# A change to a kernel

A Trainium2 kernel in Tile. Each change is traced through the code before it is run; then its result is given, and at the end why.

## The inputs

From the reference program:

~~~python
D_MODEL = 1024
BATCH = 1
SEQ = 2048
DEPTH = 1
HEAD_DIM = 64
NA_HEADS = 8
NA_WIDTH = NA_HEADS * HEAD_DIM
GRID_W = 64
NA_ROWS_MAX = 8
NA_COLS = 16
SW_HEADS = 8
SW_KV_HEADS = 2
SW_GROUP = SW_HEADS // SW_KV_HEADS
SW_WIDTH = SW_HEADS * HEAD_DIM
SW_KV_WIDTH = SW_KV_HEADS * HEAD_DIM
SW_WINDOW = 128
SW_BLOCK = 128
MIX_WIDTH = NA_WIDTH + SW_WIDTH
IN_WIDTH = 3 * NA_WIDTH + SW_WIDTH + 2 * SW_KV_WIDTH
D_FF = 2816
CONV_W = 3
ROPE_THETA = 10000.0
EPS = 1e-6
NEG = -1e30
kernel_name = "hybrid_natten_swa_convffn_block"
_drawn_inputs = setup_inputs
def setup_inputs(seed: int = 0) -> dict:
    key = jax.random.key(seed)
    ks = jax.random.split(key, 20)
    L, D = DEPTH, D_MODEL
    def nrm(k, shape, scale):
        return jax.random.normal(k, shape, jnp.float32) * scale
    return {
        "x": nrm(ks[0], (BATCH, SEQ, D), 1.0),
        "c": nrm(ks[1], (BATCH, D), 1.0),
        "w_ada": nrm(ks[2], (L, D, 6 * D), 0.5 * D ** -0.5),
        "b_ada": nrm(ks[3], (L, 6 * D), 0.02),
        "g_attn": 1.0 + nrm(ks[4], (L, D), 0.02),
        "w_in": nrm(ks[5], (L, D, IN_WIDTH), D ** -0.5),
        "na_rpb": nrm(ks[6], (L, NA_HEADS, 2 * NA_ROWS_MAX - 1, 2 * NA_COLS - 1), 0.1),
        "sw_sink": nrm(ks[7], (L, SW_HEADS), 0.5),
        "g_na_out": 1.0 + nrm(ks[8], (L, NA_WIDTH), 0.02),
        "g_sw_out": 1.0 + nrm(ks[9], (L, SW_WIDTH), 0.02),
        "w_out": nrm(ks[10], (L, MIX_WIDTH, D), MIX_WIDTH ** -0.5),
        "g_ffn": 1.0 + nrm(ks[11], (L, D), 0.02),
        "w_up": nrm(ks[12], (L, D, 2 * D_FF), D ** -0.5),
        "conv_w": nrm(ks[13], (L, CONV_W, D_FF), CONV_W ** -0.5),
        "conv_b": nrm(ks[14], (L, D_FF), 0.02),
        "w_down": nrm(ks[15], (L, D_FF, D), D_FF ** -0.5),
        "g_final": 1.0 + nrm(ks[16], (D,), 0.02),
    }
def setup_inputs(seed=0):
    import zlib
    import numpy as np
    out = dict(_drawn_inputs(seed))
    spreads = {}
    factors = {'g_attn': 8.0,
     'na_rpb': 5.609,
     'sw_sink': 8.0,
     'g_na_out': 25.826,
     'g_sw_out': 24.909,
     'g_ffn': 8.0,
     'conv_b': 23.152,
     'g_final': 8.188}
    for name, (base, spread) in spreads.items():
        noise = np.random.default_rng([zlib.crc32(name.encode()), seed]).standard_normal(out[name].shape)
        drawn = base * np.exp(spread * noise) if base else spread * noise
        out[name] = __import__('jax').numpy.asarray(drawn.astype(out[name].dtype))
    for name, factor in factors.items():
        out[name] = (out[name] * factor).astype(out[name].dtype)
    return out
~~~

## The kernel

This version passes the check below. Parts that the changes do not touch are left out, as marked.

~~~python
from contextlib import ExitStack
import concourse.bass as bass
import concourse.tile as tile
from concourse import mybir
from concourse._compat import with_exitstack
F32 = mybir.dt.float32
F32R = mybir.dt.float32r
I32 = mybir.dt.int32
AF = mybir.ActivationFunctionType
ALU = mybir.AluOpType
P = 128
S = 2048
D = 1024
KC = D // P
NT = S // P
NG = S // 512
HD = 64
NAH = 8
GW = 64
FF = 2816
NF = FF // P
# ... lines 22 to 30 left out
NR = 23
# ... lines 32 to 61 left out
):
    nc = tc.nc
    PSUM = bass.MemoryType.PSUM
    DRAM = bass.MemoryType.DRAM
    V, A, G, T = nc.vector, nc.scalar, nc.gpsimd, nc.tensor
    cp = ctx.enter_context(tc.tile_pool(name="cp", bufs=1))
    dp = ctx.enter_context(tc.tile_pool(name="dp", bufs=1, space=DRAM))
    uid = [0]
    def nm(s):
        uid[0] += 1
        return f"{s}_{uid[0]}"
    banks = {}
    def open_banks(ph, **counts):
        banks.clear()
        for use, n in counts.items():
            banks[use] = ph.enter_context(
                tc.tile_pool(name=nm("bank_" + use), bufs=n, space=PSUM, reuse_waits="tile")
            )
    def bank(use):
        return banks[use].tile([P, 512], F32, tag=use, name=nm(use))
    def mm_tile():
        return bank("mm")
    def tr_tile():
        return bank("tr")
    def sb_pool(ph, name, bufs=1, side=None):
# ... lines 87 to 98 stand in the diff
        for (ah, al), (bh, bl) in pairs:
            for lhsT, rhs in ((ah, bh), (ah, bl), (al, bh)):
# ... lines 101 to 145 stand in the diff
    nav = dp.tile([S, NAH * P], F32, tag="nav", name="nav")
    swq = dp.tile([NT, 2, HD, 2, 512], F32, tag="swq", name="swq")
    swk = dp.tile([HD, 2, 2, S], F32, tag="swk", name="swk")
    swv = dp.tile([S, 2 * P], F32, tag="swv", name="swv")
# ... lines 150 to 191 stand in the diff
        ap = sb_pool(ph, "ap", 2)
# ... lines 193 to 210 stand in the diff
                        "(k p) n -> p k n", p=P
# ... lines 212 to 236 stand in the diff
            T.matmul(p, ones, acc, start=True, stop=True)
            bb = ep.tile([P, 512], F32, tag="ada_b", name=nm("ada_b"), bufs=1)
            dma(bb, b_ada[0:1, jb * 512 : (jb + 1) * 512].broadcast_to([P, 512]))
# ... lines 240 to 259 stand in the diff
                V.tensor_tensor(lo, src, f(hi), op=ALU.subtract)
            else:
                V.scalar_tensor_tensor(lo, src, scale, f(hi), op0=ALU.mult, op1=ALU.subtract)
        def proj_T(gs, ws, dst, scale, blocked=False):
            for g in gs:
                hi, lo = hT[g]
                if blocked:
                    hi, lo = (t.rearrange("p k (i c j) -> p k c i j", c=4, j=16)[:, :, :, ::-1, :] for t in (hi, lo))
                for j in range(4):
                    ps = mm_tile()
                    js = slice(j * P, (j + 1) * P)
                    mm3(ps, 512, [((ws[k][0][:, js], ws[k][1][:, js]), (hi[:, k], lo[:, k])) for k in range(KC)])
                    e = ap.tile([P, 2, 512], F32R, tag="ev", name=nm("ev"))
                    split_out(ps, e[:, 0, :], e[:, 1, :], scale)
                    dma(
                        dst[:, j * P : (j + 1) * P, g * 512 : (g + 1) * 512].rearrange("l r t -> r l t"), e
                    )
        def proj_tile(n, ws, ncol):
            hi, lo = hT[n // 4]
            ts = slice((n % 4) * P, (n % 4 + 1) * P)
# ... lines 280 to 285 stand in the diff
                e = ap.tile([P, NAH, 2, HD], F32R, tag="ev", name=nm("ev"))
                pv = ps.rearrange("p (h d) -> p h d", d=HD)
                split_out(pv, e[:, :, 0, :], e[:, :, 1, :], 1.0)
                dst = nav.rearrange("(r c y) e -> r y c e", c=GW, y=4)
                dma(dst[n // 2, 2 * (n % 2) : 2 * (n % 2) + 2], e.rearrange("p h l d -> p (h l d)"))
        def rope(ps, n, nh):
            t = ps[:, : nh * HD].rearrange("p (h t e) -> p h t e", t=2, e=32)
            cos = rope_t[:, n, 0:32].unsqueeze(1).unsqueeze(1).broadcast_to([P, nh, 2, 32])
            ssn = rope_t[:, n, 32:96].rearrange("p (t e) -> p t e", t=2).unsqueeze(1).broadcast_to([P, nh, 2, 32])
            a = ap.tile([P, 512], F32, tag="ro_a", name=nm("ro_a"), bufs=1)
            b = ap.tile([P, 512], F32, tag="ro_b", name=nm("ro_b"), bufs=1)
            av = a[:, : nh * HD].rearrange("p (h t e) -> p h t e", t=2, e=32)
            bv = b[:, : nh * HD].rearrange("p (h t e) -> p h t e", t=2, e=32)
            V.tensor_tensor(av, t, cos, op=ALU.mult)
            V.tensor_tensor(bv, t[:, :, ::-1, :], ssn, op=ALU.mult)
            r = ap.tile([P, 512], F32, tag="ro_r", name=nm("ro_r"), bufs=3)
            G.tensor_tensor(r[:, : nh * HD], a[:, : nh * HD], b[:, : nh * HD], op=ALU.add)
            return r
        def swq_out(n, r):
            p = tr_tile()
            for j in range(4):
                T.transpose(p[:, j * P : (j + 1) * P], r[:, j * P : (j + 1) * P], ident)
            e = ap.tile([P, 2, 512], F32R, tag="ev", name=nm("ev"))
# ... lines 309 to 323 left out
                e = ap.tile([P, 2, 512], F32R, tag="ev", name=nm("ev"))
# ... lines 325 to 327 left out
        def proj_swkv(gs, ws, swq_last):
            last = []
            for n in range(4 * gs[0], 4 * gs[-1] + 4):
                if n % 4 == 0:
                    pk = tr_tile()
                ps = proj_tile(n, ws, 256)
# ... lines 334 to 340 left out
                if len(last) > 2:
                    swk_out(*last.pop(0))
            for u in last:
                swk_out(*u)
        def na_tables():
            raw = hps[1].tile([P, NR, 32], F32, tag="hhi", name="tb_raw")
            V.memset(raw, 0.0)
            for j in range(16):
                dma(raw[j : 112 + j + 1 : 16, 4:19, :], rpb[:, :, 15 - j : 47 - j])
            for i, dd in enumerate((b1u, b1i)):
                m = hps[1].tile([P, TLEN], F32, tag="hlo", name=nm("tb_m"))
                dma(m, k_namask[i])
                for s in range(3):
                    w = CW[s]
                    x0 = 8 if s == 0 else 0
                    seg = m[:, COFF[s] : COFF[s] + NR * w].rearrange("p (r x) -> p r x", x=w)
                    V.scalar_tensor_tensor(
# ... lines 358 to 387 stand in the diff
            proj_v(gs, load_w(1024, 512))
            if half == 1:
# ... lines 390 to 399 stand in the diff
    sw = {}
    def sw_begin():
        sw["mask"] = mask = kp_.tile([P, 3 * P], F32, tag="mask", name="mask", bufs=1)
        dma(mask, k_swmask)
        sw["sk"] = sk = kp_.tile([P, 8], F32, tag="sk", name="sk", bufs=1)
        dma(sk, sw_sink.broadcast_to([P, 8]))
        sw["nsk"] = nsk = kp_.tile([P, 8], F32, tag="nsk", name="nsk", bufs=1)
        V.tensor_scalar(nsk, sk, -1.0, None, op0=ALU.mult)
        sw["vsw"] = vsw = kp_.tile([P, NT, 2 * P], F32R, tag="vsw", name="vsw", bufs=1)
        for i in range(4):
            dma(vsw[:, 4 * i : 4 * i + 4, :], swv[i * 512 : (i + 1) * 512, :].rearrange("(n p) e -> p n e", p=P))
    def sw_load(n):
        j0, j1 = max(n - 1, 0), min(n + 2, NT)
# ... lines 413 to 415 left out
        kw = kp_.tile([P, 2, 2, 3 * P], F32R, tag="kw", name=nm("kw"))
        for i in range(2):
            dma(
                kw[i * HD : (i + 1) * HD, :, :, :nk],
# ... lines 420 to 426 left out
    with ExitStack() as ph:
        open_banks(ph, mm=2, po=2, tr=3, bk=1)
# ... lines 429 to 431 left out
        ep = sb_pool(ph, "ep_b", 3, side="right")
# ... lines 433 to 441 left out
        def load_tab(h, s):
            tb, w = tabs[s], CW[s]
            def src(t, ni, row, n):
# ... lines 445 to 466 left out
        def load_unit(h, cb, qk):
            w = COLS[cb]
            vt = ep.tile([P, 8, P], F32R, tag="vt", name=nm("vt"), bufs=3)
            src = nav[:, h * P : (h + 1) * P].rearrange("(r k) d -> k r d", k=4 * GW)
# ... lines 471 to 478 left out
        def na_scores(u, b):
            cb, (ta, kh, kl) = u["cb"], u["qk"]
            w = COLS[cb]
            ps = mm_tile()
# ... lines 483 to 500 left out
        def na_exp(u, b):
# ... lines 502 to 504 left out
            A.activation(
                pe[:, :n].rearrange("p (r c y) -> p r y c", c=w, y=4),
                u["st", b][:, :n].rearrange("p (r y c) -> p r y c", c=w, y=4), AF.Exp, bias=u["nmx"][:, b : b + 1], scale=-1.0,
                accum_out=u["sums"][:, b : b + 1],
# ... lines 509 to 516 left out
        def na_part(u, b, low):
            kp = 4 * COLS[u["cb"]]
            nch = ROWS[b] // 4
            hi, lo = (u[t][:kp, 4 * b : 4 * b + nch, :] for t in ("pth", "ptl"))
            src = u["tr", b][:kp, : nch * P].rearrange("p (k q) -> p k q", q=P)
# ... lines 522 to 572 left out
        engines = {getattr(mybir.EngineType, e) for e in ("PE", "DVE", "Activation", "SP")}
        def at(k):
            return (units[k // 4], k % 4) if 0 <= k < nblk else None
        with tc.manual_schedule(engines=engines):
            for i in range(nblk + 12):
# ... lines 578 to 611 left out
                    na_part(*at(i - 5), low=True)
                for step in range(4):
                    k = i - 11 - step
                    if k >= 0 and k % 4 == 0 and k < nblk:
                        na_out(units[k // 4], step)
                        if step == 3 and k // 4 % 8 == 7:
                            cs = slice(k // 32 * P, (k // 32 + 1) * P)
                            dma(nao[:, :, cs].rearrange("n p e -> p n e"), onat[:, :, cs])
    ss1 = cp.tile([P, NT], F32, tag="ss1", name="ss1")
    with ExitStack() as ph:
# ... lines 622 to 635 stand in the diff
                A.copy(hi, raw)
                G.tensor_tensor(lo, raw, f(hi), op=ALU.subtract)
            else:
                A.activation(hi, raw, AF.Copy, scale=gc)
                V.scalar_tensor_tensor(lo, raw, gc, f(hi), op0=ALU.mult, op1=ALU.subtract)
        def sw_scores(u, hd):
            nk = u["nj"] * P
            m0 = (u["j0"] - (u["n"] - 1)) * P
            ps = mm_tile()
            for i in range(2):
                T.matmul(
                    ps[:, :nk], u["ta"][:, hd % 2, hd // 2, :], u["kw"][:, hd // 4, i, :nk],
# ... lines 648 to 650 left out
            V.tensor_tensor_reduce(
                st[:, :nk], ps[:, :nk], sw["mask"][:, m0 : m0 + nk], 1.0, sw["nsk"][:, hd : hd + 1],
                ALU.add, ALU.min, u["nmx"][:, hd : hd + 1],
            )
            pe = sp.tile([P, 3 * P], F32, tag="pe", name=nm("pe"), bufs=4)
            A.activation(
                pe[:, :nk], st[:, :nk], AF.Exp, bias=u["nmx"][:, hd : hd + 1], scale=-1.0,
                accum_out=u["sums"][:, hd : hd + 1],
            )
            u["pe", hd] = pe
        def sw_probs(u, hd):
# ... lines 662 to 671 left out
            hi, lo = (t[:, :nj, e * P : (e + 1) * P] for t in u["pt"][g])
            src = tr[:, : nj * P].rearrange("p (k q) -> p k q", q=P)
# ... lines 674 to 699 left out
        def mix_part(u, i, src):
# ... lines 701 to 704 left out
            hi, lo = (t[:, 4 * i : 4 * i + 4, :] for t in u["mix"])
            A.copy(hi, trv)
            V.tensor_tensor(lo, trv, f(hi), op=ALU.subtract)
        def unit_rows(src, dst, ss):
            junk = lq.tile([P, 512], mybir.dt.bfloat16, tag="junk", name=nm("junk"), bufs=1)
# ... lines 710 to 712 left out
        def na_mix(u):
# ... lines 714 to 719 left out
            ss = sp.tile([P, 1], F32, tag="ss", name=nm("ss"))
# ... lines 721 to 725 left out
        def sw_norm(u):
# ... lines 727 to 732 left out
            on = lp.tile([P, 512], F32, tag="on", name=nm("on"))
            G.tensor_tensor(
                on.rearrange("p (h d) -> p h d", d=HD), osw.rearrange("p (h d) -> p h d", d=HD),
                es.unsqueeze(2).broadcast_to([P, 8, HD]), op=ALU.mult,
            )
            ss = sp.tile([P, 1], F32, tag="ss", name=nm("ss"))
            unit_rows(on, on, ss)
            u["on"] = on
        def out_proj(u, q):
            n, hf = u["n"], q // 4
            cs = slice(hf * 512, (hf + 1) * 512)
            mh, ml = u["mix"]
            if q == 0:
                u["xt"] = lq.tile([P, D], F32, tag="xt", name=nm("xt"))
                dma(u["xt"], xs[n * P : (n + 1) * P, :])
            if q % 4 == 0:
                u["ps"] = bank("op")
            ps, xt = u["ps"], u["xt"]
            for k in (2 * (q % 4), 2 * (q % 4) + 1):
                for i, (a, b) in enumerate(((mh, woh), (mh, wol), (ml, woh))):
                    T.matmul(ps, a[:, k, :], b[:, k, cs], start=(k == 0 and i == 0), stop=(k == 7 and i == 2))
# ... lines 754 to 762 stand in the diff
            for i in range(8 * NT + 20):
                if i < 8 * NT:
                    if i % 8 == 0 and 0 < i < 8 * NT - 8:
                        tl.append(sw_load(i // 8 + 1))
                    sw_scores(tl[i // 8], i % 8)
                if i < 8:
                    load_wout(i)
                k = i - 20
                if k >= 0:
                    out_proj(tl[k // 8], k % 8)
                k = i - 2
                if 0 <= k < 8 * NT:
                    sw_probs(tl[k // 8], k % 8)
                for g in range(2):
                    for lag, fn in ((7, sw_values), (8, sw_out)):
                        k = i - lag - 4 * g
                        if k % 8 == 0 and 0 <= k // 8 < NT:
                            fn(tl[k // 8], g)
                for lag, fn in ((9, na_mix), (12, sw_norm), (16, na_turned)):
                    k = i - lag
                    if k % 8 == 0 and 0 <= k // 8 < NT:
                        fn(tl[k // 8])
                k = i - 19
                if k % 8 == 0 and 0 <= k // 8 < NT:
                    mix_part(tl[k // 8], 1, tl[k // 8]["on"])
    kph.close()
    with ExitStack() as ph:
        open_banks(ph, mm=5, tr=3)
        hp0 = sb_pool(ph, "hp0", 1, side="right")
        lpr = sb_pool(ph, "lpr", 2, side="right")
        lp = sb_pool(ph, "lp2", 4)
        wp = sb_pool(ph, "wp2", 3)
        hpm = sb_pool(ph, "hpm")
        cvp = sb_pool(ph, "cvp", 2)
        h2 = []
        def turn(g, hp, xt):
# ... lines 799 to 814 stand in the diff
            wh, wl = w
# ... lines 816 to 827 stand in the diff
            for g in range(NG):
                gc = cvp.tile([P, 512], F32, tag="gc", name=nm("gc"))
                o = g * 512
                V.tensor_scalar(gc, gt[:, o : o + 512], cols_b[:, fc : fc + 1], None, op0=ALU.mult)
                for i in (1, 2):
                    V.scalar_tensor_tensor(
                        gc, gt[:, o + i : o + i + 512], cols_b[:, i * NF + fc : i * NF + fc + 1], gc,
                        op0=ALU.mult, op1=ALU.add,
                    )
                A.activation(gc, gc, AF.Silu, bias=cols_b[:, 3 * NF + fc : 3 * NF + fc + 1])
                ps = up(wv, g)
# ... lines 839 to 866 stand in the diff
                for g in range(NG):
                    gates(w2, g)
            for i in range(2):
                up_value(f0 + i, w2[i][1])
    with ExitStack() as ph:
        open_banks(ph, mm=8)
        wpe = sb_pool(ph, "wpe", 8, side="right")
        rp = sb_pool(ph, "rp", 3, side="right")
        fpe = sb_pool(ph, "fpe", 1)
        wpb = sb_pool(ph, "wpb", 6)
        fpl = sb_pool(ph, "fpl", 3)
        lp = sb_pool(ph, "lp3", 2)
        wpa = sb_pool(ph, "wpa", 10)
        cq = lp
        gate_f = cq.tile([P, D], F32, tag="gate_f", name="gate_f", bufs=1)
        dma(gate_f, gate_f_row.broadcast_to([P, D]))
        gfin = cq.tile([P, D], F32, tag="gfin", name="gfin", bufs=1)
        dma(gfin, g_final.rearrange("(o d) -> o d", o=1).broadcast_to([P, D]))
        ss2 = cq.tile([P, 2, NT], F32, tag="ss2", name="ss2", bufs=1)
        for hf in range(2):
            cs = slice(hf * 512, (hf + 1) * 512)
            ws = []
            for k in range(NF):
                raw = rp.tile([P, 512], F32, tag="dn_raw", name=nm("dn_raw"))
                dma(raw, w_down2[k * P : (k + 1) * P, cs])
                i = (hf * NF + k) % 24
                wp = wpe if i < 8 else wpa if i < 18 else wpb
                wh = wp.tile([P, 512], F32R, tag="dw_h", name=nm("dw_h"))
                wl = wp.tile([P, 512], F32R, tag="dw_l", name=nm("dw_l"))
                A.copy(wh, raw)
                V.tensor_tensor(wl, raw, f(wh), op=ALU.subtract)
                ws.append((wh, wl))
            for n in range(NT):
                rw = slice(n * P, (n + 1) * P)
# ... lines 901 to 917 stand in the diff
                V.tensor_tensor(x2, ps, gate_f[:, cs], op=ALU.mult)
                G.tensor_tensor(x2, x2, x1, op=ALU.add)
                A.activation(x1, x2, AF.Square, accum_out=ss2[:, hf, n : n + 1])
                if hf == 0:
                    dma(x2d[rw, :], x2)
                else:
                    xa = lp.tile([P, 512], F32, tag="xa", name=nm("xa"))
                    dma(xa, x2d[rw, :])
                    tot = lp.tile([P, 1], F32, tag="tot", name=nm("tot"))
                    V.tensor_tensor(tot, ss2[:, 0, n : n + 1], ss2[:, 1, n : n + 1], op=ALU.add)
                    r = rsqrt(lp, tot, 1, 1.0 / D)
                    V.tensor_scalar(r, r, -0.125, None, op0=ALU.mult)
                    y = lp.tile([P, D], F32, tag="y", name=nm("y"), bufs=1)
                    V.scalar_tensor_tensor(y[:, 0:512], xa, r, gfin[:, 0:512], op0=ALU.mult, op1=ALU.mult)
                    V.scalar_tensor_tensor(y[:, 512:D], x2, r, gfin[:, 512:D], op0=ALU.mult, op1=ALU.mult)
                    dma(outs[rw, :], y)
_INS = [
    "x", "c", "w_ada", "b_ada", "g_attn", "w_in", "na_rpb", "sw_sink", "g_na_out", "g_sw_out",
    "w_out", "g_ffn", "w_up", "conv_w", "conv_b", "w_down", "g_final",
]
_OUTS = [((1, S, D), "float32")]
def _shape_constants():
    import numpy as np
    ident = np.eye(P, dtype=np.float32)
    half = HD // 2
# ... lines 943 to 947 left out
    for s in range(3):
# ... lines 949 to 953 left out
        cs = np.clip(q - 8, 0, GW - 16)
# ... lines 955 to 962 left out
def kernel(**inputs):
# ... lines 964 to 975 left out
    for name, a in feed.items():
        arrays[f"in_{name}_dram"] = a
        args.append(nc.dram_tensor(f"in_{name}_dram", a.shape, _mybir.dt.from_np(a.dtype), kind="ExternalInput").ap())
    for i, (shape, dtype) in enumerate(_OUTS):
        dt = _mybir.dt.from_np(_np.dtype(dtype))
        args.append(nc.dram_tensor(f"out_{i}_dram", shape, dt, kind="ExternalOutput").ap())
# ... lines 982 to 985 left out
~~~

## The check

Each version is built for the chip and then run in the instruction-level simulator with its race detector on. The run must end, and the outputs must be finite and agree with the reference within bounds. A version can fail by a data race, a semaphore race, a deadlock, NaN or inf, wrong values, a read of memory that it has not written, or a refusal by the build. The simulator fills memory that was never written with NaN and refuses most reads of bytes that still belong to an earlier tile. Tile gives a tile its slot at its first write; tiles of one tag take their slots in the order in which the code first writes them, while other ready work may be reordered; a deadlock over slots is found when the kernel is built.

## Change 1, to the kernel above

~~~diff
--- before.py
+++ after.py
@@ -87,12 +87,12 @@
         return ph.enter_context(tc.tile_pool(name=name, bufs=bufs, side=side, reuse_waits="tile"))
     def f(ap):
         return ap.bitcast(F32)
-    def dma(dst, src):
+    def dma(dst, src, q=None):
         if dst.dtype == F32R:
             dst = f(dst)
         if src.dtype == F32R:
             src = f(src)
-        nc.sync.dma_start(dst, src)
+        (q or nc.sync).dma_start(dst, src)
     def mm3(ps, n, pairs):
         total = 3 * len(pairs)
         i = 0
@@ -101,45 +101,45 @@
                 T.matmul(ps[:, :n], lhsT, rhs, start=(i == 0), stop=(i == total - 1))
                 i += 1
     ident = cp.tile([P, P], F32, tag="ident", name="ident")
-    dma(ident, k_ident)
     ones = cp.tile([P, P], F32, tag="ones", name="ones")
-    V.memset(ones, 1.0)
     rows_a = cp.tile([P, P], F32, tag="rows_a", name="rows_a")
     rows_b = cp.tile([P, P], F32, tag="rows_b", name="rows_b")
     def rows_of(ap):
         return ap.rearrange("o (r p) -> (o r) p", p=P)
-    dma(rows_a[0:8], rows_of(c))
-    dma(rows_a[8:56], rows_of(b_ada))
-    dma(rows_a[56:64], rows_of(g_attn))
-    dma(rows_a[64:72], rows_of(g_ffn))
-    dma(rows_a[72:76], rows_of(g_na))
-    dma(rows_a[76:80], rows_of(g_sw))
-    dma(rows_b[0:66], conv_w.rearrange("o k (r p) -> (o k r) p", p=P))
-    dma(rows_b[66:88], rows_of(conv_b))
-    cols_a = cp.tile([P, 80], F32, tag="cols_a", name="cols_a")
-    cols_b = cp.tile([P, 88], F32, tag="cols_b", name="cols_b")
+    cols_a = cp.tile([P, 64], F32, tag="cols_a", name="cols_a")
+    cols_b = cp.tile([P, 104], F32, tag="cols_b", name="cols_b")
     sc = cp.tile([P, KC], F32, tag="sc", name="sc")
-    B_ADA, G_ATTN, G_FFN, G_MIX = 8, 56, 64, 72
+    B_ADA, G_ATTN, G_FFN, G_MIX = 8, 56, 88, 96
     modc = cp.tile([P, 32], F32, tag="modc", name="modc")
     gate_a = cp.tile([P, D], F32, tag="gate_a", name="gate_a")
     gate_f_row = dp.tile([1, D], F32, tag="gate_f_row", name="gate_f_row")
-    def rsqrt(pool, ss, n, scale):
+    def rsqrt_steps(z, pool, ss, n, scale):
         v = [pool.tile([P, n], F32, tag=f"rs_v{i}", name=nm("rs_v")) for i in range(3)]
         V.tensor_scalar(v[0], ss, scale, EPS, op0=ALU.mult, op1=ALU.add)
+        yield
         h = pool.tile([P, n], I32, tag="rs_h", name=nm("rs_h"))
         V.tensor_scalar(h, v[0].bitcast(I32), 1, None, op0=ALU.logical_shift_right)
-        z = pool.tile([P, n], F32, tag="rs_z", name=nm("rs_z"))
+        yield
         V.tensor_scalar(z.bitcast(I32), h, -1.0, float(0x5F3759DF), op0=ALU.mult, op1=ALU.add)
         for i in (1, 2):
             V.tensor_scalar(v[i], v[0], 0.25**i, None, op0=ALU.mult)
         t = pool.tile([P, n], F32, tag="rs_t", name=nm("rs_t"))
         for i in range(3):
+            yield
             if n == 1:
                 V.scalar_tensor_tensor(t, z, v[i], z, op0=ALU.mult, op1=ALU.mult)
             else:
                 V.tensor_tensor(t, z, z, op=ALU.mult)
+                yield
                 V.tensor_tensor(t, t, v[i], op=ALU.mult)
+            yield
             V.scalar_tensor_tensor(z, t, -3.0, z, op0=ALU.add, op1=ALU.mult)
+    def rs_tile(pool, n):
+        return pool.tile([P, n], F32, tag="rs_z", name=nm("rs_z"))
+    def rsqrt(pool, ss, n, scale):
+        z = rs_tile(pool, n)
+        for _ in rsqrt_steps(z, pool, ss, n, scale):
+            pass
         return z
     naq = dp.tile([2, 512, S], F32, tag="naq", name="naq")
     nak = dp.tile([2, 512, S], F32, tag="nak", name="nak")
@@ -150,42 +150,74 @@
     b1u = dp.tile([P, TLEN], F32, tag="b1u", name="b1u")
     b1i = dp.tile([P, TLEN], F32, tag="b1i", name="b1i")
     nao = dp.tile([16, P, 512], F32, tag="nao", name="nao")
-    x1d = dp.tile([S, D], F32, tag="x1d", name="x1d")
+    x1d = [dp.tile([512, D], F32, tag=f"x1d{g}", name=f"x1d{g}") for g in range(NG)]
     x2d = dp.tile([S, 512], F32, tag="x2d", name="x2d")
-    ffd = dp.tile([NT, P, NF, P], F32, tag="ffd", name="ffd")
+    ffd = [
+        [dp.tile([4, P, NF // 2, P], F32, tag=f"ffd{g}{i}", name=f"ffd{g}{i}") for i in range(2)] for g in range(NG)
+    ]
     xs = x.rearrange("o s d -> (o s) d")
+    def x_rows(g):
+        return xs[g * 512 : (g + 1) * 512, :]
     outs = out.rearrange("o s d -> (o s) d")
     w_ada2 = w_ada.rearrange("o k n -> (o k) n")
     w_in2 = w_in.rearrange("o k n -> (o k) n")
     w_out2 = w_out.rearrange("o k n -> (o k) n")
     w_up2 = w_up.rearrange("o k n -> (o k) n")
     w_down2 = w_down.rearrange("o k n -> (o k) n")
-    def ln_load(pool, xpool, g, src, ss=None, nx=4):
-        xt = []
-        sst = pool.tile([P, 4], F32, tag="ln_ss", name=nm("ln_ss")) if ss is None else ss
+    def ln_tiles(xpool, nx, late=None):
+        return [
+            (late if late and t > 1 else xpool).tile(
+                [P, D], F32, tag="big", name=nm("ln_x"), bufs=2 if late and t > 1 else nx
+            )
+            for t in range(4)
+        ]
+    def ln_load(xt, src):
         for t in range(4):
-            xi = xpool.tile([P, D], F32, tag="big", name=nm("ln_x"), bufs=nx)
-            dma(xi, src[(4 * g + t) * P : (4 * g + t + 1) * P, :])
-            if ss is None:
-                junk = pool.tile([P, D], mybir.dt.bfloat16, tag="ln_j", name=nm("ln_j"), bufs=1)
-                A.activation(junk, xi, AF.Square, accum_out=sst[:, t : t + 1])
-            xt.append(xi)
-        r = rsqrt(pool, sst, 4, 1.0 / D)
+            dma(xt[t], src[t * P : (t + 1) * P, :])
+    def ln_squares(pool, xt, ss=None, ts=range(4)):
+        if ss is None:
+            ss = pool.tile([P, 4], F32, tag="ln_ss", name=nm("ln_ss"))
+        for t in ts:
+            junk = pool.tile([P, D], mybir.dt.bfloat16, tag="ln_j", name=nm("ln_j"), bufs=1)
+            A.activation(junk, xt[t], AF.Square, accum_out=ss[:, t : t + 1])
+        return ss
+    def ln_norm(pool, xt, ss, on_act=(), z=None):
+        r = z or rsqrt(pool, ss, 4, 1.0 / D)
+        if on_act:
+            V.tensor_scalar(r, r, -0.125, None, op0=ALU.mult)
         for t in range(4):
-            V.tensor_scalar(xt[t], xt[t], r[:, t : t + 1], -0.125, op0=ALU.mult, op1=ALU.mult)
-        return xt
-    def ln_turn(pool, xt, hi, lo, a_col, s_col):
+            if t in on_act:
+                A.activation(xt[t], xt[t], AF.Copy, scale=r[:, t : t + 1])
+            else:
+                V.tensor_scalar(
+                    xt[t], xt[t], r[:, t : t + 1], 1.0 if on_act else -0.125, op0=ALU.mult, op1=ALU.mult
+                )
+    def ln_tr(xt, kc):
+        p = tr_tile()
+        for t in range(4):
+            T.transpose(p[:, t * P : (t + 1) * P], xt[t][:, kc * P : (kc + 1) * P], ident)
+        return p
+    def ln_turn(pool, xt, hi, lo, a_col, s_col, nv=2, turned=None, act=0):
+        turned = turned or {}
         for kc in range(KC):
-            p = tr_tile()
-            for t in range(4):
-                T.transpose(p[:, t * P : (t + 1) * P], xt[t][:, kc * P : (kc + 1) * P], ident)
-            v = pool.tile([P, 512], F32, tag="ln_v", name=nm("ln_v"), bufs=2)
-            V.tensor_scalar(
-                v, p, modc[:, a_col + kc : a_col + kc + 1], modc[:, s_col + kc : s_col + kc + 1],
-                op0=ALU.mult, op1=ALU.add,
-            )
+            p = turned.pop(kc) if kc in turned else ln_tr(xt, kc)
+            v = pool.tile([P, 512], F32, tag="ln_v", name=nm("ln_v"), bufs=nv)
+            ac, sh = modc[:, a_col + kc : a_col + kc + 1], modc[:, s_col + kc : s_col + kc + 1]
+            if kc < act:
+                A.activation(v, p, AF.Identity, scale=ac, bias=sh)
+            else:
+                V.tensor_scalar(v, p, ac, sh, op0=ALU.mult, op1=ALU.add)
             A.copy(hi[:, kc, :], v)
-            (V if kc % 2 else G).tensor_tensor(lo[:, kc, :], v, f(hi[:, kc, :]), op=ALU.subtract)
+            (V if kc % 2 and kc >= act else G).tensor_tensor(lo[:, kc, :], v, f(hi[:, kc, :]), op=ALU.subtract)
+            yield
+    def interleave(*parts):
+        parts = list(parts)
+        while parts:
+            for it in list(parts):
+                try:
+                    next(it)
+                except StopIteration:
+                    parts.remove(it)
     with ExitStack() as ph:
         open_banks(ph, mm=5, tr=3)
         wp = sb_pool(ph, "wp", 11)
@@ -193,18 +225,14 @@
         hps = [sb_pool(ph, f"h{i}") for i in (2, 0, 1)]
         hps = [hps[1], hps[2], hps[0]]
         ep = sb_pool(ph, "ep", 2)
-        p_ = tr_tile()
-        T.transpose(p_[:, :80], rows_a[:80, :], ident[:80, :80])
-        V.tensor_copy(cols_a, p_[:, :80])
-        p_ = tr_tile()
-        T.transpose(p_[:, :88], rows_b[:88, :], ident[:88, :88])
-        V.tensor_copy(cols_b, p_[:, :88])
-        A.activation(sc, cols_a[:, 0:8], AF.Silu)
         rope_t = ap.tile([P, NT, 96], F32, tag="rope", name="rope_t", bufs=1)
-        def ada_load(jb):
+        def ada_tile(jb):
             hp = hps[1] if jb in (2, 3) else hps[2]
-            w = hp.tile([P, KC, 512], F32, tag="hhi" if jb % 2 else "hlo", name=nm("ada_w"))
-            for q in range(4):
+            return hp.tile([P, KC, 512], F32, tag="hhi" if jb % 2 else "hlo", name=nm("ada_w"))
+        def ada_load(jb, w=None, qs=range(4)):
+            if w is None:
+                w = ada_tile(jb)
+            for q in qs:
                 dma(
                     w[:, 2 * q : 2 * q + 2, :],
                     w_ada2[q * 2 * P : (q + 1) * 2 * P, jb * 512 : (jb + 1) * 512].rearrange(
@@ -212,25 +240,30 @@
                     ),
                 )
             return w
-        def ada_acc(w, k0=0):
-            acc = ep.tile([P, 512], F32, tag="ada_acc", name=nm("ada_acc"))
-            V.tensor_scalar(acc, w[:, k0, :], sc[:, k0 : k0 + 1], None, op0=ALU.mult)
-            for kc in range(k0 + 1, KC):
+        def ada_steps(acc, w):
+            V.tensor_scalar(acc, w[:, 0, :], sc[:, 0:1], None, op0=ALU.mult)
+            for kc in range(1, KC):
+                yield
                 V.scalar_tensor_tensor(acc, w[:, kc, :], sc[:, kc : kc + 1], acc, op0=ALU.mult, op1=ALU.add)
+        def acc_tile():
+            return ep.tile([P, 512], F32, tag="ada_acc", name=nm("ada_acc"))
+        def ada_acc(w):
+            acc = acc_tile()
+            for _ in ada_steps(acc, w):
+                pass
             return acc
-        def ada_cols(ws, jb, dst, scale_of=None, npe=0):
+        def ada_turn(accs):
             p = tr_tile()
-            for i, w in enumerate(ws):
-                acc = ada_acc(w, npe)
+            for i, acc in enumerate(accs):
                 for m in range(4):
-                    ms = slice(m * P, (m + 1) * P)
-                    col = p[:, 4 * i + m : 4 * i + m + 1]
-                    for kc in range(npe):
-                        T.matmul(col, w[:, kc, ms], sc[:, kc : kc + 1], start=(kc == 0), stop=False)
-                    T.matmul(col, acc[:, ms], ones[:, 0:1], start=(npe == 0), stop=True)
-            V.tensor_tensor(dst, p[:, :8], cols_a[:, B_ADA + 4 * jb : B_ADA + 4 * jb + 8], op=ALU.add)
-            if scale_of is not None:
-                V.scalar_tensor_tensor(dst, dst, 1.0, scale_of, op0=ALU.add, op1=ALU.mult)
+                    T.matmul(p[:, 4 * i + m : 4 * i + m + 1], acc[:, m * P : (m + 1) * P], ones[:, 0:1], start=True, stop=True)
+            return p
+        def ada_shift(dst, p, jb):
+            n = dst.shape[1]
+            V.tensor_tensor(dst, p[:, :n], cols_a[:, B_ADA + 4 * jb : B_ADA + 4 * jb + n], op=ALU.add)
+        def ada_scale(dst, p, jb, g):
+            ada_shift(dst, p, jb)
+            V.scalar_tensor_tensor(dst, dst, 1.0, g, op0=ALU.add, op1=ALU.mult)
         def ada_row(jb, dst=None):
             acc = ada_acc(ada_load(jb))
             p = tr_tile()
@@ -240,20 +273,21 @@
             V.tensor_tensor(bb if dst is None else dst, p, bb, op=ALU.add)
             return bb
         hT = {}
+        def turn_h(g, xt, **kw):
+            hT[g] = tuple(hps[g % 3].tile([P, KC, 512], F32R, tag=t, name=nm(t)) for t in ("hhi", "hlo"))
+            return ln_turn(ep, xt, *hT[g], 8, 0, **kw)
         def make_h(g, xt):
-            hT[g] = tuple(hps[g % 3].tile([P, KC, 512], F32R, tag=t, name=nm(t)) for t in ("hhi", "hlo"))
-            ln_turn(ep, xt, *hT[g], 8, 0)
+            interleave(turn_h(g, xt))
+        def load_w_part(c0, n, kc, eng):
+            raw = ap.tile([P, n], F32, tag="w_raw", name=nm("w_raw"), bufs=3)
+            dma(raw, w_in2[kc * P : (kc + 1) * P, c0 : c0 + n])
+            wh = wp.tile([P, n], F32R, tag="w_hi", name=nm("w_hi"))
+            wl = wp.tile([P, n], F32R, tag="w_lo", name=nm("w_lo"))
+            A.copy(wh, raw)
+            eng.tensor_tensor(wl, raw, f(wh), op=ALU.subtract)
+            return wh, wl
         def load_w(c0, n):
-            ws = []
-            for kc in range(KC):
-                raw = ap.tile([P, n], F32, tag="w_raw", name=nm("w_raw"), bufs=3)
-                dma(raw, w_in2[kc * P : (kc + 1) * P, c0 : c0 + n])
-                wh = wp.tile([P, n], F32R, tag="w_hi", name=nm("w_hi"))
-                wl = wp.tile([P, n], F32R, tag="w_lo", name=nm("w_lo"))
-                A.copy(wh, raw)
-                (V if kc % 2 else G).tensor_tensor(wl, raw, f(wh), op=ALU.subtract)
-                ws.append((wh, wl))
-            return ws
+            return [load_w_part(c0, n, kc, V if kc % 2 else G) for kc in range(KC)]
         def split_out(src, hi, lo, scale):
             A.activation(hi, src, AF.Copy, scale=scale)
             if scale == 1.0:
@@ -280,6 +314,21 @@
             ps = mm_tile()
             mm3(ps, ncol, [((hi[:, k, ts], lo[:, k, ts]), (ws[k][0], ws[k][1])) for k in range(KC)])
             return ps
+        def proj_first(g, ws, dst, scale):
+            hi, lo = (t.rearrange("p k (i c j) -> p k c i j", c=4, j=16)[:, :, :, ::-1, :] for t in hT[g])
+            ps = [mm_tile() for j in range(4)]
+            for k in range(KC):
+                for j in range(4):
+                    wh, wl = (t[:, j * P : (j + 1) * P] for t in ws[k])
+                    for i, (a, b) in enumerate(((wh, hi), (wh, lo), (wl, hi))):
+                        T.matmul(ps[j], a, b[:, k], start=(k == 0 and i == 0), stop=(k == KC - 1 and i == 2))
+                yield
+            for j in range(4):
+                if j:
+                    yield
+                e = ap.tile([P, 2, 512], F32R, tag="ev", name=nm("ev"))
+                split_out(ps[j], e[:, 0, :], e[:, 1, :], scale)
+                dma(dst[:, j * P : (j + 1) * P, g * 512 : (g + 1) * 512].rearrange("l r t -> r l t"), e)
         def proj_v(gs, ws):
             for n in range(4 * gs[0], 4 * gs[-1] + 4):
                 ps = proj_tile(n, ws, 512)
@@ -358,30 +407,98 @@
                         seg, raw[:, :, x0 : x0 + w], -1.0, seg, op0=ALU.mult, op1=ALU.add
                     )
                 dma(dd, m)
-        aw = [ada_load(0)]
-        xt = ln_load(ep, ep, 0, xs)
-        aw += [ada_load(jb) for jb in (1, 2, 3)]
-        ada_cols(aw[:2], 0, modc[:, 0:8], npe=3)
-        ada_cols(aw[2:], 2, modc[:, 8:16], cols_a[:, G_ATTN : G_ATTN + 8], npe=3)
+        def mod_half(j, accs):
+            p = ada_turn(accs)
+            ada_shift(modc[:, 4 * j : 4 * j + 4], p, j)
+            ada_scale(
+                modc[:, 8 + 4 * j : 12 + 4 * j], p[:, 4:8], 2 + j, cols_a[:, G_ATTN + 4 * j : G_ATTN + 4 * j + 4]
+            )
+        def steps(*parts):
+            for it in parts:
+                next(it)
+        with tc.manual_schedule(engines={getattr(mybir.EngineType, e) for e in ("PE", "DVE", "Activation", "Pool", "SP")}):
+            V.memset(ones, 1.0)
+            A.activation(sc[:, 0:1], ones[:, 0:1], AF.Silu)
+            aw = [None] * 4
+            aw[0] = ada_load(0, qs=(0,))
+            dma(ident, k_ident)
+            dma(rows_a[0:8], rows_of(c))
+            ada_load(0, aw[0], (1,))
+            dma(rows_a[8:56], rows_of(b_ada))
+            dma(rows_a[56:64], rows_of(g_attn))
+            ada_load(0, aw[0], (2, 3))
+            xt = ln_tiles(ep, 4)
+            ln_load(xt, x_rows(0))
+            aw[2] = ada_load(2)
+            p_ = tr_tile()
+            T.transpose(p_[:, :64], rows_a[:64, :], ident[:64, :64])
+            V.tensor_copy(cols_a, p_[:, :64])
+            A.activation(sc, cols_a[:, 0:8], AF.Silu)
+            accs = [ada_acc(aw[0]), acc_tile()]
+            ss = ln_squares(ep, xt)
+            acc2 = ada_steps(accs[1], aw[2])
+            z = rs_tile(ep, 4)
+            steps(acc2)
+            interleave(acc2, rsqrt_steps(z, ep, ss, 4, 1.0 / D))
+            ln_norm(ep, xt, ss, range(4), z)
+            ws = [load_w_part(0, 512, 0, G)]
+            ws += [load_w_part(0, 512, k, G) for k in (1, 2)]
+            turned = {k: ln_tr(xt, k) for k in (0, 1)}
+            mod_half(0, accs)
+            aw[1] = ada_load(1)
+            turned[2] = ln_tr(xt, 2)
+            turn = turn_h(0, xt, turned=turned, act=4)
+            first = proj_first(0, ws, naq, -0.125)
+            steps(turn, turn)
+            ws.append(load_w_part(0, 512, 3, G))
+            steps(turn, first, turn)
+            aw[3] = ada_load(3)
+            accs = [ada_acc(aw[i]) for i in (1, 3)]
+            ws += [load_w_part(0, 512, k, G) for k in (4, 5)]
+            steps(first, first)
+            turned[4] = ln_tr(xt, 4)
+            mod_half(1, accs)
+            turned[5] = ln_tr(xt, 5)
+            ws.append(load_w_part(0, 512, 6, G))
+            steps(first, turn, turn)
+            ws.append(load_w_part(0, 512, 7, V))
+            x1 = hps[2].tile([P, KC, 512], F32, tag="hlo", name="ln_x1").rearrange("p (t a) b -> p t (a b)", t=4)
+            x1 = [x1[:, t, :] for t in range(4)]
+            ln_load(x1, x_rows(1))
+            dma(rows_b[0:66], conv_w.rearrange("o k (r p) -> (o k r) p", p=P))
+            dma(rows_b[66:88], rows_of(conv_b))
+            dma(rows_b[88:96], rows_of(g_ffn))
+            dma(rows_b[96:100], rows_of(g_na))
+            dma(rows_b[100:104], rows_of(g_sw))
+            dma(rope_t, k_rope.rearrange("(n p) e -> p n e", p=P))
+            ss = ln_squares(ep, x1, ts=(0, 1))
+            steps(turn, first)
+            ln_squares(ep, x1, ss, (2, 3))
+            steps(turn)
+            ln_norm(ep, x1, ss, (1, 3))
+            steps(first, first, first)
+            turn = turn_h(1, x1)
+            steps(first, turn, first, turn)
+            interleave(first)
+            interleave(turn, proj_first(1, ws, naq, -0.125))
+            p_ = tr_tile()
+            T.transpose(p_[:, :104], rows_b[:104, :], ident[:104, :104])
+            V.tensor_copy(cols_b, p_[:, :104])
         for half in range(2):
             gs = (2 * half, 2 * half + 1)
-            ws = load_w(0, 512)
-            if half == 0:
-                make_h(0, xt)
-                proj_T((0,), ws, naq, -0.125, blocked=True)
-                make_h(1, ln_load(ep, ep, 1, xs))
-                proj_T((1,), ws, naq, -0.125, blocked=True)
-            else:
+            if half == 1:
+                ws = load_w(0, 512)
                 proj_T((2,), ws, naq, -0.125, blocked=True)
                 make_h(3, xt)
                 proj_T((3,), ws, naq, -0.125, blocked=True)
             proj_T(gs, load_w(512, 512), nak, 1.0)
             if half == 0:
-                dma(rope_t, k_rope.rearrange("(n p) e -> p n e", p=P))
                 for i in range(2):
                     ada_row(4 + i, gate_a[:, i * 512 : (i + 1) * 512])
-                ada_cols([ada_load(jb) for jb in (6, 7)], 6, modc[:, 16:24])
-                ada_cols([ada_load(jb) for jb in (8, 9)], 8, modc[:, 24:32], cols_a[:, G_FFN : G_FFN + 8])
+                p_ = ada_turn([ada_acc(ada_load(jb)) for jb in (6, 7)])
+                ada_shift(modc[:, 16:24], p_, 6)
+                p_ = ada_turn([ada_acc(ada_load(jb)) for jb in (8, 9)])
+                ada_scale(modc[:, 24:32], p_, 8, cols_b[:, G_FFN : G_FFN + 8])
                 for i in range(2):
                     gf = ada_row(10 + i)
                     dma(gate_f_row[:, i * 512 : (i + 1) * 512], gf[0:1, :])
@@ -390,10 +507,15 @@
                 na_tables()
             ws = load_w(1536, 512)
             if half == 0:
-                make_h(2, ln_load(ep, ep, 2, xs))
+                xt = ln_tiles(ep, 4)
+                ln_load(xt, x_rows(2))
+                ln_norm(ep, xt, ln_squares(ep, xt))
+                make_h(2, xt)
             last = proj_swq(gs, ws)
             if half == 0:
-                xt = ln_load(ep, ep, 3, xs)
+                xt = ln_tiles(ep, 4)
+                ln_load(xt, x_rows(3))
+                ln_norm(ep, xt, ln_squares(ep, xt))
             proj_swkv(gs, load_w(2048, 256), last)
     kph = ExitStack()
     kp_ = sb_pool(kph, "kp", 2)
@@ -622,14 +744,14 @@
         open_banks(ph, mm=2, po=1, op=2, tr=3)
         wop = sb_pool(ph, "wop")
         lq = sb_pool(ph, "lq", 2)
-        lp = sb_pool(ph, "lp", 2)
         sp = sb_pool(ph, "sp2", 2, side="right")
+        lp = sb_pool(ph, "lp", 2, side="right")
         woh = wop.tile([P, 8, D], F32R, tag="woh", name="woh")
         wol = wop.tile([P, 8, D], F32R, tag="wol", name="wol")
         def load_wout(kc):
             raw = lp.tile([P, D], F32, tag="wo_raw", name=nm("wo_raw"), bufs=3)
             dma(raw, w_out2[kc * P : (kc + 1) * P, :])
-            gc = cols_a[:, G_MIX + kc : G_MIX + kc + 1]
+            gc = cols_b[:, G_MIX + kc : G_MIX + kc + 1]
             hi, lo = woh[:, kc, :], wol[:, kc, :]
             if kc % 2:
                 G.tensor_scalar(raw, raw, gc, 1.0, op0=ALU.mult, op1=ALU.mult)
@@ -754,9 +876,9 @@
             if q % 4 == 3:
                 t = lq.tile([P, 512], F32, tag="gt", name=nm("gt"))
                 V.tensor_tensor(t, ps, gate_a[:, cs], op=ALU.mult)
-                G.tensor_tensor(xt[:, cs], xt[:, cs], t, op=ALU.add)
+                (V if n == NT - 1 else G).tensor_tensor(xt[:, cs], xt[:, cs], t, op=ALU.add)
             if q == 7:
-                dma(x1d[n * P : (n + 1) * P, :], xt)
+                dma(x1d[n // 4][n % 4 * P : (n % 4 + 1) * P, :], xt, A)
                 junk = lq.tile([P, D], mybir.dt.bfloat16, tag="junk2", name=nm("junk"), bufs=1)
                 A.activation(junk, xt, AF.Square, accum_out=ss1[:, n : n + 1])
         with tc.manual_schedule(engines={mybir.EngineType.PE}):
@@ -799,16 +921,19 @@
             h2.append(
                 tuple(hp.tile([P, KC, 512], F32R, tag=f"h2{i}{g}", name=f"h2{i}{g}") for i in "hl")
             )
-            ln_turn(lpr, xt, *h2[g], 24, 16)
-        def load(g, pool, nx):
-            return ln_load(lpr, pool, g, x1d, ss=ss1[:, 4 * g : 4 * g + 4], nx=nx)
-        def load_up(c0):
-            raw = lp.tile([P, KC, P], F32, tag="big", name=nm("up_raw"), bufs=4)
+            return ln_turn(lpr, xt, *h2[g], 24, 16, nv=3)
+        def load(g, pool, nx, late=None):
+            xt = ln_tiles(pool, nx, late)
+            ln_load(xt, x1d[g])
+            ln_norm(lpr, xt, ss1[:, 4 * g : 4 * g + 4])
+            return xt
+        def load_up(c0, pool=None, eng=None):
+            raw = (pool or lp).tile([P, KC, P], F32, tag="big", name=nm("up_raw"), bufs=6 if pool else 4)
             dma(raw, w_up2[:, c0 : c0 + P].rearrange("(k p) n -> p k n", p=P))
             wh = wp.tile([P, KC, P], F32R, tag="uw_h", name=nm("uw_h"))
             wl = wp.tile([P, KC, P], F32R, tag="uw_l", name=nm("uw_l"))
             A.copy(wh, raw)
-            G.tensor_tensor(wl, raw, f(wh), op=ALU.subtract)
+            (eng or G).tensor_tensor(wl, raw, f(wh), op=ALU.subtract)
             return wh, wl
         def up(w, g):
             ps = mm_tile()
@@ -816,12 +941,14 @@
             hi, lo = h2[g]
             mm3(ps, 512, [((wh[:, k, :], wl[:, k, :]), (hi[:, k, :], lo[:, k, :])) for k in range(KC)])
             return ps
-        def up_gate(fc):
-            return load_up(FF + fc * P), cvp.tile([P, S + 2], F32, tag="gt", name=nm("gt"))
+        def up_gate(fc, pool=None, eng=None):
+            return load_up(FF + fc * P, pool, eng), cvp.tile([P, S + 2], F32, tag="gt", name=nm("gt"))
+        def gate_ends(gt):
+            V.memset(gt[:, 0:1], 0.0)
+            V.memset(gt[:, S + 1 : S + 2], 0.0)
         def gate_cols(wg, gt, g):
             if g == 0:
-                V.memset(gt[:, 0:1], 0.0)
-                V.memset(gt[:, S + 1 : S + 2], 0.0)
+                gate_ends(gt)
             A.copy(gt[:, 1 + g * 512 : 1 + (g + 1) * 512], up(wg, g))
         def up_value(fc, gt):
             wv = load_up(fc * P)
@@ -839,28 +966,40 @@
                 fo = cvp.tile([P, 512], F32, tag="fo", name=nm("fo"))
                 V.tensor_tensor(fo, ps, gc, op=ALU.mult)
                 dma(
-                    ffd[4 * g : 4 * g + 4, :, fc, :].rearrange("n p t -> p n t"),
+                    ffd[g][fc // 11][:, :, fc % 11, :].rearrange("n p t -> p n t"),
                     fo.rearrange("p (n t) -> p n t", t=P),
                 )
         def gates(w2, g):
             for wg, gt in w2:
                 gate_cols(wg, gt, g)
-        with tc.high_priority(600):
-            xt = load(0, lp, 4)
-            w2 = [up_gate(i) for i in range(2)]
-            turn(0, hp0, xt)
-        with ExitStack() as xph:
-            xp = sb_pool(xph, "xp", 8)
-            xt1, xt2 = load(1, xp, 8), load(2, xp, 8)
-            gates(w2, 0)
-            turn(1, hpm, xt1)
-            gates(w2, 1)
-            xt = load(3, lp, 4)
-            turn(2, hpm, xt2)
-            gates(w2, 2)
-        hp3 = sb_pool(ph, "hp3")
-        turn(3, hp3, xt)
-        gates(w2, 3)
+        def gate_steps(w2, g):
+            hi, lo = h2[g]
+            for (wh, wl), gt in w2:
+                if g == 0:
+                    gate_ends(gt)
+                ps = mm_tile()
+                for k in range(KC):
+                    for i, (a, b) in enumerate(((wh, hi), (wh, lo), (wl, hi))):
+                        T.matmul(ps, a[:, k, :], b[:, k, :], start=(k == 0 and i == 0), stop=(k == KC - 1 and i == 2))
+                    if k % 2:
+                        yield
+                A.copy(gt[:, 1 + g * 512 : 1 + (g + 1) * 512], ps)
+        with tc.manual_schedule(engines={mybir.EngineType.PE}):
+            with ExitStack() as xph:
+                xp = sb_pool(xph, "xp", 6, side="right")
+                xpl = sb_pool(xph, "xpl", 2, side="right")
+                with tc.high_priority(600):
+                    xt = load(0, lp, 4)
+                    w2 = [up_gate(0, xp, V), up_gate(1, xp)]
+                    interleave(turn(0, hp0, xt))
+                    xt1 = load(1, xp, 6)
+                interleave(turn(1, hpm, xt1), gate_steps(w2, 0))
+                xt2 = load(2, xp, 6, late=xpl)
+                xt = load(3, lp, 4)
+                interleave(turn(2, hpm, xt2), gate_steps(w2, 1))
+            hp3 = sb_pool(ph, "hp3")
+            interleave(turn(3, hp3, xt), gate_steps(w2, 2))
+            interleave(gate_steps(w2, 3))
         for f0 in range(0, NF, 2):
             if f0:
                 w2 = [up_gate(f0 + i) for i in range(2)]
@@ -901,17 +1040,16 @@
                 ff = []
                 for i in range(2):
                     fp = fpe if (2 * n + i) % 4 == 0 else fpl
-                    ks = slice(11 * i, 11 * i + 11)
                     fr, fh, fl = (
                         fp.tile([P, 11, P], dt, tag=t, name=nm(t))
                         for t, dt in (("fr", F32), ("fh", F32R), ("fl", F32R))
                     )
-                    dma(fr, ffd[n, :, ks, :])
+                    dma(fr, ffd[n // 4][i][n % 4])
                     A.copy(fh, fr)
                     V.tensor_tensor(fl, fr, f(fh), op=ALU.subtract)
                     ff += [(fh[:, k, :], fl[:, k, :]) for k in range(11)]
                 x1 = lp.tile([P, 512], F32, tag="x1", name=nm("x1"))
-                dma(x1, x1d[rw, cs])
+                dma(x1, x1d[n // 4][n % 4 * P : (n % 4 + 1) * P, cs])
                 ps = mm_tile()
                 mm3(ps, 512, list(zip(ff, ws)))
                 x2 = lp.tile([P, 512], F32, tag="x2", name=nm("x2"))
~~~

### Trace

1. The diff, hunk by hunk.
 - `dma` gains a queue argument. The loads of `ident`, `rows_a` and `rows_b` and the memset of `ones` leave the top. `cols_a` becomes 64 wide and `cols_b` 104; `G_FFN` is 88 and `G_MIX` 96.
 - `rsqrt` becomes a generator with a caller-made `z`.
 - `x1d` is split into 4 DRAM tiles, `ffd` into 4 x 2. `ln_load` is split into tiles, loads, squares and norm; `ln_turn` becomes a generator.
 - The ada helpers lose their partial PE sums; `load_w_part` and `proj_first` are new (four `mm` banks).
 - The start runs under `manual_schedule` on five engines; `x1` borrows the `hps[2]` slot `hlo`.
 - Output phase: `lp` moves right, `gc` comes from `cols_b`, the `x1d` store goes to ScalarE's queue, and the last add may be VectorE's.
 - FFN start: pools `xp` (6) and `xpl` (2) on the right, `nv=3`, PE in manual order, `gate_steps`. The `ffd` and `x1d` readers follow the split.

2. Column tables. `rows_a` is filled in 0:8, 8:56 and 56:64, and `T.transpose(p_[:, :64], rows_a[:64, :], ident[:64, :64])` reads exactly those. `rows_b` gets 0:66, 66:88, 88:96, 96:100 and 100:104, and the transpose reads 104 rows. `G_MIX + kc` covers 96..103 of `cols_b`, the g_na and g_sw rows. The highest b_ada column is 8+4*11+3 = 55. `cols_b` is first read by the scale of block 8, after its copy. Every read byte has a writer.

3. Modulation. `mod_half(0)` takes sums of blocks 0 and 2: p columns 0:4 go to modc 0:4, columns 4:8 to modc 8:12. `mod_half(1)` takes blocks 1 and 3, giving 4:8 and 12:16. Is a column of `modc` read early? `steps(turn, turn)` and `steps(turn, first, turn)` run kc 0..3, which need modc 0:4 and 8:12. kc 4 runs only in `steps(first, turn, turn)`, after `mod_half(1)`. Each matmul in `ada_turn` starts and stops in one instruction, so clearing the bank's written bits loses no partial sum.

4. Does `turned[4]` reach the generator? `turned = turned or {}` runs at the first `next`, when the dict holds keys 0, 1 and 2, so the same object is kept. Keys 4 and 5 are added later and found; 3, 6 and 7 call `ln_tr`.

5. The first projection by hand. k=0 is taken after kc 2, with ws[0..3]; k=1,2 with six parts; k=3 before part 7; k=4 beside kc 6; then kc 7; then `steps(first, first, first)` is k=5,6,7. `ws +=` and `append` change the list that the generator holds. The next call does j=0 and stops before j=1; `steps(first, turn, first, turn)` finishes j=0 and 1, and `interleave(first)` does 2 and 3. `hi, lo` were taken from `hT[0]` at the first call, so setting `hT[1]` does not disturb them. The four accumulation groups lie in four banks, so one group's `first_mm` leaves the others' bits alone; the Trainium skill's PSUM page confines the clear to one bank. All k terms are summed once.

6. Could the fixed order deadlock over slots? Walk the trace order.
 - `tr`, three banks: p_ is freed by the copy; turned 0 and 1 plus the mod p fill three; the mod p's readers precede turned[2]. Later turned[4], mod p and turned[5] fill three, all others released.
 - `mm`, five: four for group 0, all split out before group 1's first matmul.
 - `w_raw`, three: part 3 follows part 0's copy and subtraction. `w_hi`/`w_lo` use 8 of 11.
 - `ada_acc`, two: the second pair follows the first `ada_turn`.
 - `hps`: blocks 0, 1, 2, 3 sit in h2.hlo, h2.hhi, h1.hlo, h1.hhi. `x1` takes h2.hlo after block 0's sum. hT[1] takes both h1 slots after blocks 2 and 3 are summed.
 - `big` in `ep` has four tiles in four slots; `ev` tiles are stored before reuse.

 At each first write the releases needed were traced earlier, so the trace itself is an order that runs. The cycle does not form.

7. Values of the norm. Old: x * r * -0.125. With `on_act`, r is multiplied by -0.125 once, ScalarE scales by r, and the VectorE tiles use 1.0; without it the factor stays -0.125. For group 1 with (1, 3), tiles 0 and 2 use 1.0 on the scaled r. `z` is written by `rsqrt_steps` before `ln_norm` reads it. `interleave` drains both generators, so all three Newton rounds and kc 1..7 of `acc2` run.

8. Operand legality. `A.activation(v, p, AF.Identity, scale=ac, bias=sh)` reads PSUM with [P, 1] operands, which the ScalarE page of the Trainium skill allows. GpSimd takes `v` and `hi`, or `raw` and `wh`, all in SBUF. The warm-up writes `sc[:, 0:1]` from `ones`, after the memset, and the real Silu overwrites it on the same engine. The `x1` view "(t a) b" with t=4, a=2 yields 1024 contiguous elements per row tile.

9. DRAM splits. The `x1d` store writes `x1d[n // 4][n % 4 * P ...]`; `load(g)` reads four 128-row pieces, and the last phase the same expression. `ffd[g][fc // 11][:, :, fc % 11, :]` covers fc 0..10 and 11..21; `ffd[n // 4][i][n % 4]` is [P, 11, P], the shape of `fr`. Does moving the store to ScalarE's queue drop an order against SP's reads? Both sides go through Tile tiles, whose accesses are tracked across processors, so the semaphore is generated.

10. FFN slots. `xp` gets two weight raws, then four `x` tiles: six. Group 2's tiles 0 and 1 reuse slots of the raws, already split; tiles 2 and 3 take `xpl`. Group 3 reuses `lp` after turn 0. `turn(1, ...)` appends h2[1] while `gate_steps(w2, 0)` reads h2[0]; the last is `gate_steps(w2, 3)` after turn 3. Each gate group lies in one bank and runs 24 matmuls with one start and one stop; `gate_ends` writes both pad columns. PE order never puts a consumer before its producer.

11. FFN space in bytes: hp0 32768, hpm 65536, lp 16384, wp 24576, cvp 16448+8192, lpr 6144+384, xp and xpl 32768. That is 203200. `cp` printed: 2048+256+416+32+128+4096+64 = 7040. Total 210240 against about 212992 (208 KiB): it fits by some 2.7 KB. `hp3` opens after `xph` closes and takes the same 32768. `cp` tiles made in omitted lines, if any, are not visible.

12. Weighing. No fault follows from the printed lines. The riskiest new access is `x1` in the `hps[2]` slot `hlo` under five fixed queues; it is closed by `accs = [ada_acc(aw[0]), acc_tile()]`, whose sum over block 0 precedes that load. The remaining doubts are the narrow FFN space and manual scheduling around pools and priorities. The forecast is a pass.

Verdict before the run: it passes the check (chance of passing: 80 in 100).

### Result

The version passed the check.

## Why change 1 passed

A near version deadlocked:

~~~text
DeadlockException: Deadlock detected!
Tile ada_w_157_1007 (needed by I-1008, InstDMACopy from kernel.py::95) is waiting for a slot of tag 'hlo' of pool 'h2' (bufs=1); all of that tag's slots are held by ln_x1_398.
Tile ada_b_164_1042 (needed by I-1043, InstDMACopy from kernel.py::95) is waiting for a slot of tag 'ada_b' of pool 'ep' (bufs=1); all of that tag's slots are held by ada_b_160_1023.
Tile ada_w_167_1059 (needed by I-1060, InstDMACopy from kernel.py::95) is waiting for a slot of tag 'hhi' of pool 'h2' (bufs=1); all of that tag's slots are held by ada_w_161_1026.
[cut]
~~~

From that version to this one (the hunks that bear on the fault; 6 others are left out):

~~~diff
--- before.py
+++ after.py
@@ -444,10 +472,14 @@
             dma(rows_b[100:104], rows_of(g_sw))
             dma(rope_t, k_rope.rearrange("(n p) e -> p n e", p=P))
-            steps(turn, turn, turn, first, turn, first, first)
-            ss = ln_squares(ep, x1)
-            ln_norm(ep, x1, ss, True)
-            steps(first)
+            ss = ln_squares(ep, x1, ts=(0, 1))
+            steps(turn, first)
+            ln_squares(ep, x1, ss, (2, 3))
+            steps(turn)
+            ln_norm(ep, x1, ss, (1, 3))
+            steps(first, first, first)
             turn = turn_h(1, x1)
-            interleave(first, turn, proj_first(1, ws, naq, -0.125))
+            steps(first, turn, first, turn)
+            interleave(first)
+            interleave(turn, proj_first(1, ws, naq, -0.125))
             p_ = tr_tile()
             T.transpose(p_[:, :104], rows_b[:104, :], ident[:104, :104])
~~~

The easiest place to break is where projection group 1 takes over group 0's `mm` banks. `open_banks(ph, mm=5, tr=3)` gives five; each `proj_first` takes four.

This version runs `steps(first, turn, first, turn)`, which splits j=0 and 1, then `interleave(first)`, which splits j=2 and 3. Only then does `interleave(turn, proj_first(1, ws, naq, -0.125))` start. All four old banks have their readers traced before group 1's first matmul.

The near version ran `interleave(first, turn, proj_first(1, ws, naq, -0.125))`. Its printed lines hold the last four of the eight `turn` calls and four calls of `first`, so at most k=0..3 stood before them and round 1 split j=0 at most, while group 1's k=0 already writes four tiles: one in the spare bank, then those of j=0, 1 and 2. The split of j=2 comes in round 3 at the earliest, behind round 2's `A.copy(hi[:, kc, :], v)` for kc=1 on ScalarE. That copy needs the kc=1 transposes, which TensorE holds behind the k=0 matmuls. `manual_schedule` fixes both orders, so the cycle closes.

The message shows a likely consequence: the remaining transposes of x1 never run, so `ln_x1_398` keeps its `hlo` slot and the later `ada_w_157_1007` waits. It is cut and prints no `mm` tile. The bank cycle itself is read from the code: fixed order plus slot reuse.

On a chip. No chip run of this version is shown, and a pass in the simulator leaves that open.

The trace in hindsight. The forecast was right. Step 6 decided it: "four for group 0, all split out before group 1's first matmul" is the exact condition that the near version broke, and step 5's count of `first` supports it: eight calls for k=0..7, then j=0, j=1, and j=2 and 3 in `interleave(first)`. Step 12 ranked the load of `x1` into `hlo` as riskiest; the near run shows that slot only as a place where the stall appears, and the bank hand-over was the sharper risk. Step 11's sum, 203200 + 7040 = 210240, recounts; its doubt about unseen `cp` tiles is settled by the build. Step 9's ordering by Tile and step 10's PE order hold in this run.

To carry over. When generators are interleaved under a fixed order on several engines, check for each tile's first write that the readers freeing its slot stand earlier in the trace, counting PSUM banks across the hand-over from one group to the next.
